# A change to a kernel

A Trainium2 kernel in Tile. Each change is traced through the code before it is run; then its result is given, and at the end why.

## The inputs

From the reference program:

~~~python
D_MODEL = 1024
BATCH = 1
SEQ = 256
DEPTH = 1
CHUNK = 64
HEAD_DIM = 64
N_BRANCH = 4
BRANCH_WIDTH = D_MODEL // N_BRANCH
CONV_WIDTH = 3
SC_WIDTH = BRANCH_WIDTH
SB_HEADS = BRANCH_WIDTH // HEAD_DIM
SB_WIDTH = SB_HEADS * HEAD_DIM
SB_BLOCK = 128
RW_HEADS = BRANCH_WIDTH // HEAD_DIM
RW_WIDTH = RW_HEADS * HEAD_DIM
RW_DECAY_LORA = 64
RW_A_LORA = 64
RW_GATE_LORA = 128
RW_GN_EPS = 64e-5
RW_DECAY_SCALE = math.exp(-0.5)
SG_GROUPS = 4
SG_WIDTH = BRANCH_WIDTH
SG_GROUP_WIDTH = SG_WIDTH // SG_GROUPS
SG_CHUNK = 128
D_FF = ((8 * D_MODEL // 3 + 127) // 128) * 128
RMS_EPS = 1e-6
LN_EPS = 1e-5
SC_OFF = 0
SB_OFF = SC_OFF + 3 * SC_WIDTH
RW_OFF = SB_OFF + 3 * SB_WIDTH
RW_COLS = 3 * RW_WIDTH + RW_DECAY_LORA + RW_A_LORA + RW_GATE_LORA
SG_OFF = RW_OFF + RW_COLS
GATE_OFF = SG_OFF + 2 * SG_WIDTH
IN_COLS = GATE_OFF + N_BRANCH * D_MODEL
N_META = 16
NORM_EPS = 1e-6
SSM_WIDTH = D_MODEL // 2
SSM_GROUP = 16
SSM_GROUPS = SSM_WIDTH // SSM_GROUP
SSM_STATE = 64
def setup_inputs(seed=0):
    out = dict(first_inputs(seed))
    for name, value in second_inputs(seed + 1).items():
        if name != "x":
            out[name + "_2"] = value
    return out
def setup_inputs(seed=0):
    import zlib
    import numpy as np
    out = dict(_drawn_inputs(seed))
    spreads = {}
    factors = {'rw_w2': 2.784,
     'rw_a0': 4.538,
     'rw_k_k': 29.028,
     'rw_k_a': 4.3,
     'rw_gn_g': 4.486,
     'rw_gn_b': 8.0,
     'sg_ln_g': 8.0,
     'sg_ln_b': 46.047,
     'sg_b': 4.116,
     'ssm_a_re_2': 64.0,
     'ssm_a_im_2': 41.152,
     'ssm_log_dt_2': 42.104,
     'ssm_b_re_2': 50.36,
     'ssm_b_im_2': 51.648,
     'ssm_c_re_2': 50.368,
     'ssm_c_im_2': 51.184,
     'ssm_w_glu_2': 9.986,
     'ssm_b_glu_2': 64.0,
     'ml_conv_b_2': 3.068,
     'ml_norm_g_2': 4.722,
     'norm2_g_2': 13.486,
     'final_norm_g_2': 7.885,
     'ml_skip_2': 3.424}
    for name, (base, spread) in spreads.items():
        noise = np.random.default_rng([zlib.crc32(name.encode()), seed]).standard_normal(out[name].shape)
        drawn = base * np.exp(spread * noise) if base else spread * noise
        out[name] = jnp.asarray(drawn.astype(out[name].dtype))
    for name, factor in factors.items():
        out[name] = (out[name] * factor).astype(out[name].dtype)
    return out
~~~

## The kernel

This version passes the check below. Parts that the changes do not touch are left out, as marked.

~~~python
import math
import numpy as np
import concourse.bass as bass
import concourse.tile as tile
from concourse import mybir
F32 = mybir.dt.float32
F32R = mybir.dt.float32r
U32 = mybir.dt.uint32
AF = mybir.ActivationFunctionType
ALU = mybir.AluOpType
AX = mybir.AxisListType
PSUM = bass.MemoryType.PSUM
P = 128
D = 1024
T1 = 256
NM = 16
T2 = T1 + NM
DFF = 2816
NFF = DFF // P
DECAY = math.exp(-0.5)
NE = 128
TOPK = 16
BIG = 1.0e30
NORM_EPS = 1e-6
RW_ORDER = (6, 2, 3, 0, 1, 4, 5, 7)
BR_ORDER = (0, 1, 3, 2)
RATE = 1.3
RATE2 = 2.0
DEBUG = False
def _tiles(w, nts, kts, order):
    k, n = w.shape
    t = w.reshape(k // P, P, n // P, P)[:, :, nts][kts]
    t = t.transpose(2, 0, 1, 3) if order == "nk" else t.transpose(0, 2, 1, 3)
    return t.reshape(-1, P, P)
def _segments():
    k8 = list(range(8))
    segs = [("rw", "w_in", [12 + n for n in RW_ORDER], k8, "nk")]
    segs.append(("sbqk", "w_in", [6, 7, 8, 9], k8, "nk"))
    segs.append(("sbv", "w_in", [10, 11], k8, "kn"))
    segs.append(("sgv", "w_in", [22, 23], k8, "kn"))
    segs.append(("sgu", "w_in", [20, 21], k8, "nk"))
    segs.append(("sc", "w_in", [2, 4, 0, 3, 5, 1], k8, "nk"))
    for b in BR_ORDER:
        m = ("sc_out", "sb_out", "rw_out", "sg_out")[b]
        pair = [(f"gate{b}", "w_in", [24 + b * 8 + n for n in k8], k8, "nk"), (f"br{b}", m, k8, [0, 1], "nk")]
        segs += pair[::-1] if b == BR_ORDER[-1] else pair
    segs.append(("wo", "w_o", k8, k8, "nk"))
    for i in range(NFF + 1):
        if i < NFF:
            segs.append((f"up{i}", "w_up", [i, NFF + i], k8, "nk"))
        if i:
            segs.append((f"dn{i - 1}", "w_down", k8, [i - 1], "kn"))
    w2 = "w_in_2"
    segs.append(("us", w2, [0, 1, 2, 3], k8, "nk"))
    segs.append(("xm", w2, [4 + n for n in k8], k8, "nk"))
    segs.append(("zm0", w2, [12, 13, 14, 15], k8, "kn"))
    segs.append(("zm1", w2, [16, 17, 18, 19], k8, "kn"))
    segs.append(("gs", w2, [20 + n for n in k8], k8, "nk"))
    segs.append(("gm", w2, [28 + n for n in k8], k8, "nk"))
    segs.append(("glu", "ssm_w_glu_2", [0, 1, 2, 3], [0, 1, 2, 3], "nk"))
    segs.append(("so", "w_ssm_out_2", k8, [0, 1, 2, 3], "nk"))
    segs.append(("mo", "w_ml_out_2", k8, k8, "nk"))
    segs.append(("w2", "w_out_2", k8, k8, "nk"))
    segs.append(("pq", "peer_w_q_2", list(range(16)), k8, "nk"))
    return segs
SEGS = _segments()
SEG_BASE = {}
_n = 0
for _s in SEGS:
    SEG_BASE[_s[0]] = _n
    _n += len(_s[2]) * len(_s[3])
N_TILES = _n
N_UNITS = N_TILES // 8
COLS = [
# ... lines 75 to 79 left out
COL = {}
# ... lines 81 to 84 left out
N_COLS = _c
ROWS = [("rw_w0", 256), ("rw_gn_g", 256), ("rw_gn_b", 256), ("sg_ln_g", 256), ("sg_ln_b", 256)]
ROW = {}
# ... lines 88 to 91 left out
N_ROWS = _c
# ... lines 93 to 95 left out
    same = (a // 64) == (b // 64)
# ... lines 97 to 116 left out
def _constants2():
    r = np.arange(P)
    sel = np.zeros((P, 4, P))
    for h in range(4):
        sel[h, h] = 1
    fsel = np.zeros((P, 4))
    fsel[4 + np.arange(4), np.arange(4)] = 1
    out = {"le": r[:, None] <= r[None, :], "le16": r[:, None] <= r[None, :] + NM, "sel": sel.reshape(P, -1), "fsel": fsel}
    return {k: np.asarray(v, np.float32) for k, v in out.items()}
# ... lines 126 to 132 left out
def _s5_layout(one):
    lam = np.stack([one("ssm_a_re_2"), one("ssm_a_im_2"), np.repeat(one("ssm_log_dt_2")[:, None], 64, 1)])
    lam = lam.reshape(3, 16, P).transpose(2, 0, 1).reshape(P, 48)
    bp, cp = np.zeros((P, 2, 16, 32), np.float32), np.zeros((P, 2, 16, 32), np.float32)
    for i, z in enumerate(("re", "im")):
        b, c = one(f"ssm_b_{z}_2"), one(f"ssm_c_{z}_2")
        for g in range(32):
            q, e = g // 2, g % 2
            bp[e * 64:(e + 1) * 64, i, q, e * 16:(e + 1) * 16] = b[g]
            cp[e * 64:(e + 1) * 64, i, q, e * 16:(e + 1) * 16] = c[g].T
    d = np.tile(one("ssm_d_2").reshape(16, 32).T, (4, 1))
    return np.concatenate([lam, bp.reshape(P, -1), cp.reshape(P, -1), d], 1)
def _ml_layout(one):
    def fm(w):
        return w.reshape(8, P, 4).transpose(1, 0, 2).reshape(P, 32)
# ... lines 148 to 157 left out
_CST = _constants()
CST = {}
# ... lines 160 to 163 left out
N_CST = _c
def _layout(x):
    f = {k: np.asarray(v) for k, v in x.items()}
    def one(name):
        a = f[name]
        return a if name.startswith("final_norm_g") else a[0]
    def fm(a):
        n, t = a.shape[1] // P, a.shape[0]
        return np.ascontiguousarray(a.T.reshape(n, P, t).transpose(1, 0, 2))
# ... lines 173 to 192 left out
    def __init__(self, t):
        self.t, self.at = t, 0
    def a(self, *shape):
        n = int(np.prod(shape))
        assert self.at + n <= 4096, self.at + n
        v = self.t[:, self.at:self.at + n]
        self.at += n
        if len(shape) == 2:
            v = v.rearrange("p (a b) -> p a b", a=shape[0])
        elif len(shape) == 3:
            v = v.rearrange("p (a b c) -> p a b c", a=shape[0], b=shape[1])
        return v
def _bc(ap, axis, n):
    v = ap.unsqueeze(axis)
    shape = list(v.shape)
    shape[axis] = n
    return v.to_broadcast(shape)
class _K:
    def __init__(self, ctx, tc, I):
        self.tc, self.nc, self.I = tc, tc.nc, I
        self.misc = ctx.enter_context(tc.tile_pool(name="misc", bufs=1))
        self.bigp = ctx.enter_context(tc.tile_pool(name="big", bufs=8))
        self.g8p = ctx.enter_context(tc.tile_pool(name="g8", bufs=3))
        self.wp = ctx.enter_context(tc.tile_pool(name="w", bufs=4))
        self.dram = ctx.enter_context(tc.tile_pool(name="dram", bufs=1, space=bass.MemoryType.DRAM))
        self.pl = ctx.enter_context(tc.tile_pool(name="pl", bufs=4, space=PSUM))
        self.pd = ctx.enter_context(tc.tile_pool(name="pd", bufs=2, space=PSUM))
        self.src = [I["W"][u] for u in range(N_UNITS)] + [I["U"][i] for i in range(NE)] + [I["V"][i] for i in range(NE)]
        self.raw, self.units, self.done = [], {}, 0
        self.at = -1
        self.bg, self.credit, self.rate = [], 0.0, RATE
        self.half = None
        self.n = 0
    def name(self, s):
        self.n += 1
        return f"{s}{self.n}"
    def big(self, s, dt=F32):
        return _Space(self.bigp.tile([P, 4096], dt, name=self.name(s), tag="big"))
    def g8(self, s, shape=(8, T2), dt=F32):
        return self.g8p.tile([P, *shape], dt, name=self.name(s), tag="g8")
    def ps(self, s):
        return self.pl.tile([P, 512], F32, name=self.name(s), tag="pl")
    def ps2(self, s):
        self.half = None
        return self.pd.tile([P, 1024], F32, name=self.name(s), tag="pd")
    def pm_(self, s):
        if self.half is None:
            t = self.ps2(s)
            self.half = t[:, 512:]
            return t[:, :512]
        t, self.half = self.half, None
        return t
    def load(self, end):
        while len(self.raw) < min(end, len(self.src)):
            raw = self.wp.tile([P, 8, P], F32, name=self.name("wr"), tag="wr", bufs=4)
            self.nc.sync.dma_start(raw, self.src[len(self.raw)])
            self.raw.append(raw)
    def enter(self, u):
        self.at = u
        for v in range(u + 1, u + 4):
            self.load(v)
            self.ahead(v)
        self.load(u + 7)
        self.units.pop(u - 2, None)
        self.tick()
    def ahead(self, end):
        nc = self.nc
        while self.done < min(end, len(self.raw)):
            raw = self.raw[self.done]
            hi = self.wp.tile([P, 8, P], F32R, name=self.name("wh"), tag="wh", bufs=4)
            nc.scalar.copy(hi, raw)
            lo = self.wp.tile([P, 8, P], F32R, name=self.name("wl"), tag="wl", bufs=4)
            nc.vector.tensor_tensor(lo, raw, hi.bitcast(F32), ALU.subtract)
            self.units[self.done] = hi, lo
            self.raw[self.done] = None
            self.done += 1
    def tick(self):
        self.credit = min(self.credit + self.rate, 2 * self.rate)
        for gen in list(self.bg):
            if self.credit <= 0:
                break
            c = next(gen, None)
            if c is None:
                self.bg.remove(gen)
                if DEBUG:
                    print("done", gen.__name__, "at unit", self.at)
            else:
                self.credit -= c
    def start(self, gen):
        self.bg.append(gen)
        return gen
    def finish(self, gen):
        if gen in self.bg:
            n = sum(1 for _ in gen)
            self.bg.remove(gen)
            if DEBUG:
                print("left", gen.__name__, n, "at unit", self.at)
    def stream(self, u):
        if u > self.at:
            self.enter(u)
        return self.units[u]
    def unit(self, i):
        u, j = divmod(i, 8)
        return self.stream(u) + (j,)
    def w(self, seg, i):
        hi, lo, j = self.unit(SEG_BASE[seg] + i)
        return hi[:, j], lo[:, j]
    def mm3(self, out, wh, wl, ah, al, first, last):
        mm = self.nc.tensor.matmul
        mm(out, wh, ah, start=first, stop=False)
        mm(out, wh, al, start=False, stop=False)
        mm(out, wl, ah, start=False, stop=last)
    def lin(self, seg, i0, kt, hi, lo, out):
        for k in range(kt):
            wh, wl = self.w(seg, i0 + k)
            self.mm3(out, wh, wl, hi(k), lo(k), k == 0, k == kt - 1)
    def lin_nat(self, seg, hi, lo, outs, tsl, n2=2, kt=8, i0=0):
        mm = self.nc.tensor.matmul
        for k in range(kt):
            b = SEG_BASE[seg] + i0 + k * n2
            wh, wl, j = self.unit(b)
            rh = wh[:, j:j + n2].rearrange("p a b -> p (a b)")
            rl = wl[:, j:j + n2].rearrange("p a b -> p (a b)")
            for o, s in zip(outs, tsl):
                mm(o, hi(k)[:, s], rh, start=k == 0, stop=False)
                mm(o, hi(k)[:, s], rl, start=False, stop=False)
                mm(o, lo(k)[:, s], rh, start=False, stop=k == kt - 1)
    def split(self, hi, lo, src):
        self.nc.scalar.copy(hi, src)
        self.nc.vector.tensor_tensor(lo, src, hi.bitcast(F32), ALU.subtract)
    def pre(self, hi, lo, x, g):
        self.nc.scalar.activation(hi, x, AF.Copy, scale=g)
        self.nc.vector.scalar_tensor_tensor(lo, x, g, hi.bitcast(F32), ALU.mult, ALU.subtract)
    def square(self, k, x):
        s = self.misc.tile([P, T2], F32, name=self.name("sq"), tag="hn" if k else "rs", bufs=2 if k else 1)[:, :T1]
        self.nc.scalar.activation(s, x, AF.Square)
        if k == 0:
            self.part = [s, None]
        elif k < 7:
            self.nc.gpsimd.tensor_tensor(self.part[0], self.part[0], s, ALU.add)
        else:
            self.part[1] = s
    def rstd(self):
        nc = self.nc
        ms = self.ps("ms")[:, :T1]
        for i, s in enumerate(self.part):
            nc.tensor.matmul(ms, self.ones, s, start=i == 0, stop=i == 1)
        rs = self.misc.tile([P, T2], F32, name=self.name("rs"), tag="rs")
        nc.scalar.activation(rs[:, :T1], ms, AF.Sqrt, bias=self.eps, scale=1.0 / D)
        nc.vector.reciprocal(rs[:, :T1], rs[:, :T1])
        return rs[:, :T1]
    def normed(self, x, g, rs, hi, lo, T):
        for k in range(8):
            h = self.misc.tile([P, T2], F32, name=self.name("hn"), tag="hn", bufs=2)[:, :T]
            self.nc.vector.scalar_tensor_tensor(h, x[:, k], self.cols[:, g + k:g + k + 1], rs, ALU.mult, ALU.mult)
            self.split(hi[:, k, :T], lo[:, k, :T], h)
            yield 0.8
def _prep(K, dump):
    nc, I, cols = K.nc, K.I, K.cols
    g = nc.gpsimd
    act, mm, tp = nc.scalar.activation, nc.tensor.matmul, nc.tensor.transpose
    tt, ts, stt = nc.vector.tensor_tensor, nc.vector.tensor_scalar, nc.vector.scalar_tensor_tensor
    EW, CX, TT, ZZ, BX = (K.big(f"s5{i}") for i in range(5))
# ... lines 356 to 369 left out
    def expand(w, e, dst):
        g.tensor_tensor(dst.rearrange("p (a b) -> p a b", b=4), _bc(w[:, 4 * e:4 * e + 4], 1, 32), _bc(msk, 2, 4), ALU.mult)
    K.s5 = ew, cx, tz, z2, tmp, pw, u4
    K.mlf = TT, M5, mp, nqk, wv, fold, ex, expand
# ... lines 374 to 376 left out
    B = raw[:, 48:1072].rearrange("p (a b c) -> p a b c", a=2, b=16)
    C = raw[:, 1072:2096].rearrange("p (a b c) -> p a b c", a=2, b=16)
# ... lines 379 to 384 left out
    for _ in range(4):
        yield 0.1
    v = [sc[:, i] for i in range(32)]
    dt, rho, th, n, r, sn, cs_, hs, den, kr, ki, u, w = v[:13]
    act(dt, ld, AF.Exp)
    tt(rho, lr, dt, ALU.mult)
    tt(th, li, dt, ALU.mult)
    act(rho, rho, AF.Exp)
    ts(n, th, 1.0 / (2 * math.pi), 12582912.0, ALU.mult, ALU.add)
# ... lines 394 to 402 left out
    act(hs, r, AF.Sin, scale=0.5)
# ... lines 404 to 419 left out
    tt(w, u, li, ALU.mult)
    tt(ki, ki, w, ALU.subtract)
    tt(kr, kr, den, ALU.mult)
    tt(ki, ki, den, ALU.mult)
    yield 0.4
    def cmul(dr, di, xr_, xi, yr, yi, a, b, f):
        f(a, xr_, yr, ALU.mult)
        f(b, xi, yi, ALU.mult)
        f(dr, a, b, ALU.subtract)
        f(a, xr_, yi, ALU.mult)
        f(b, xi, yr, ALU.mult)
        f(di, a, b, ALU.add)
# ... lines 432 to 454 left out
    for _ in range(18):
        yield 0.1
    for i in range(2):
        for q4 in range(4):
            pt = K.ps("pt")
            for j in range(4):
                mm(pt[:, j * P:(j + 1) * P], bx[i][:, 4 * q4 + j].rearrange("p a b -> p (a b)"), K.ident, start=True, stop=True)
            nc.scalar.copy(ew[:, 4 * q4:4 * q4 + 4, i], pt.rearrange("p (a b) -> p a b", a=4))
            yield 0.1
    pk = K.ps("pk")
# ... lines 465 to 492 left out
def _block2(K, X, eps, dump, stop):
    nc, I, cols = K.nc, K.I, K.cols
    g = nc.gpsimd
    act, mm, tp = nc.scalar.activation, nc.tensor.matmul, nc.tensor.transpose
    tt, ts, stt = nc.vector.tensor_tensor, nc.vector.tensor_scalar, nc.vector.scalar_tensor_tensor
    scopy, vcopy = nc.scalar.copy, nc.vector.tensor_copy
    xr = X[:, :, NM:]
    ew, cx, tz, z2, tmp, pw, u4 = K.s5
    y4 = tmp[:, 0:1024].rearrange("p (a b) -> p a b", a=16)
    TT, M5, mp, nqk, wv, fold, ex, expand = K.mlf
    def col(name, i=0):
        return cols[:, COL[name] + i:COL[name] + i + 1]
# ... lines 505 to 507 left out
    M1, M2 = (K.big(f"ml{i}") for i in range(2))
    xp, xc = M1.a(8, 275), M2.a(8, T2)
    us = M2.a(4, 4, 68)
    yv = M1.a(4, T1)
    vx = M5.a(3, 4, 257)
    hb = K.misc.tile([P, 4], F32, name="hbglu")
    ts(hb, cols[:, COL["ssm_b_glu_2"]:COL["ssm_b_glu_2"] + 4], 0.5, None, ALU.mult)
    nc.gpsimd.memset(xp[:, :, 0:3], 0.0)
    dg = K.misc.tile([P, 4, P], F32, name="dg", tag="ix")
# ... lines 517 to 532 left out
    def spread():
        pq = K.ps("pq")
        for j in (2, 3, 0, 1):
            mm(pq[:, j * P:(j + 1) * P], K.ones, dg[:, j], start=True, stop=True)
        scopy(qq[:, NM:], pq[:, 256:512])
        r2b = K.misc.tile([P, T2], F32, name="r2b", tag="rs")[:, :T1]
        scopy(r2b, pq[:, 0:256])
        return r2b
    def residual(r2b):
        for k in range(8):
            stt(xr[:, k], xr[:, k], col("final_norm_g", k), r2b, ALU.mult, ALU.mult)
            yield 0.4
    wait = []
    for n in range(4):
        p = K.ps("us")
        K.lin("us", n * 8, 8, hh, hl, p[:, :T2])
        wait.append((n, p))
        if n == 0:
# ... lines 551 to 553 left out
        if n >= 2:
            for n, p in wait:
                v = lambda z: z.rearrange("p (j t) -> p t j", t=4)
                tt(us[:, n], v(p[:, :T2]), v(qq), ALU.mult)
            wait = []
    def ssm():
        yield 0.1
        du = K.dram.tile([P, 1088], F32, name="du")
# ... lines 562 to 576 left out
        K.bg.sort(key=[ml_, sc, res].index)
        K.e_done = True
# ... lines 579 to 593 left out
        N = 68
        for i, d in enumerate(lv):
            m = len(range(2 * d - 1, N, 2 * d))
            if m:
                yield from step(i, slice(2 * d - 1, N, 2 * d), slice(d - 1, d - 1 + 2 * d * (m - 1) + 1, 2 * d))
        for i, d in reversed(list(enumerate(lv))):
            m = len(range(3 * d - 1, N, 2 * d))
            if m:
                yield from step(i, slice(3 * d - 1, N, 2 * d), slice(2 * d - 1, 2 * d - 1 + 2 * d * (m - 1) + 1, 2 * d))
        for h in range(2):
            p = K.pm_("py")
# ... lines 605 to 612 left out
        dy = K.dram.tile([P, 1024], F32, name="dy")
# ... lines 614 to 622 left out
        K.R1 = K.big("s5r", F32R)
        K.yh, K.yl = K.R1.a(4, T1), K.R1.a(4, T1)
        K.split(K.yh, K.yl, yv)
        yield 1.1
    def xm(n):
        p = K.ps("xm")
        K.lin("xm", n * 8, 8, hh, hl, p[:, :T2])
        tt(xp[:, n, 3:], p[:, :T2], qq, ALU.mult)
        act(xc[:, n], xp[:, n, 3:], AF.Identity, bias=col("ml_conv_b_2", n), scale=col("ml_conv_w_2", 24 + n))
        K.xm = n
    K.xm, K.e_done = -1, False
    KT_ = [(0, P, 0), (P, P, 1), (2 * P, NM, 2)]
    GR = K.misc.tile([P, 4 * T2], F32, name="GR", tag="ix")
    ssq = K.misc.tile([P, 16], F32, name="ssq")
    K.hz_done = False
    def memory():
        for n in range(8):
# ... lines 640 to 642 left out
            for j in range(3):
                stt(c, xp[:, n, j:j + T2], col("ml_conv_w_2", 8 * j + n), c, ALU.mult, ALU.add)
            yield 1.25
            if n % 4 == 3:
                act(xc[:, n - 3:n + 1], xc[:, n - 3:n + 1], AF.Silu)
        dump("xc", xc)
        while not K.e_done:
            yield 0.1
        for t0, w, i in KT_:
            g.memset(vx[:w, i, :, 256:257], 1.0)
        for e in range(8):
# ... lines 654 to 656 left out
            p = K.pm_("pk")
            mm(p[:, :T2], ex[:, e % 2], xc[:, e], start=True, stop=True)
            act(kT[:, e], p[:, :T2], AF.Copy, scale=1.0 / 16)
            p = K.pm_("pv")
            for t0, w, i in KT_:
                mm(p[:w, i * P:(i + 1) * P], xp[:, e, 3 + t0:3 + t0 + w], ex[:, 2], start=True, stop=True)
            o = (e % 2) * P
            scopy(vx[:, 0:2, e // 2, o:o + P], p[:, 0:2 * P].rearrange("p (a b) -> p a b", a=2))
            scopy(vx[:NM, 2, e // 2, o:o + P], p[:NM, 2 * P:3 * P])
        pg = K.pm_("pg")
        for e in range(8):
            mm(pg[:8, :T2], fold[:, 0, e], xc[:, e], start=e == 0, stop=False)
        for e in range(8):
            mm(pg[:8, :T2], fold[:, 1, e], xp[:, e, 3:], start=False, stop=e == 7)
        ga, gl, gB, gM = (GR[:, i * T2:(i + 1) * T2] for i in range(4))
        act(ga[:8], pg[:8, :T2], AF.Identity, bias=mp[:8, 480:481])
        act(gl[:8], ga[:8], AF.Abs)
        act(gl[:8], gl[:8], AF.Exp, scale=-1.0)
        act(gl[:8], gl[:8], AF.Ln, bias=1.0)
        stt(gl[:8], ga[:8], 0.0, gl[:8], ALU.min, ALU.subtract)
        yield 0.4
        pf = K.pm_("pf")
        mm(pf[:4, :T2], cs("fsel")[:8], gl[:8], start=True, stop=True)
        scopy(gB[:4], pf[:4, :T2])
        scan = nc.vector.tensor_tensor_scan
        one = K.ones[:4, 0:1].to_broadcast([4, T2])
        scan(gB[:4], one, gB[:4], 0.0, ALU.mult, ALU.add)
        tt(gl[:4], ga[:4], gB[:4], ALU.subtract)
        scan(gM[:4], one, gl[:4], 0.0, ALU.mult, ALU.max)
        tt(gB[:4], gB[:4], gM[:4], ALU.add)
        act(gB[:4], gB[:4], AF.Exp, scale=-1.0)
        gc = K.misc.tile([P, 20], F32, name="gcol")
        yield 0.4
        pt = K.pm_("pt")
        for t0, w, i in KT_:
            o = (0, 4, 16)[i]
            tp(pt[:w, o:o + 4], gl[:4, t0:t0 + w], K.ident[:4, :4])
        for t in range(2):
            tp(pt[:, 8 + t * 4:12 + t * 4], gB[:4, NM + t * P:NM + (t + 1) * P], K.ident[:4, :4])
        vcopy(gc[:, 0:16], pt[:, 0:16])
        vcopy(gc[:NM, 16:20], pt[:NM, 16:20])
        while not K.hz_done:
            yield 0.1
        act(hz, hz, AF.Copy, bias=0.5, scale=0.5)
        for e in range(8):
            act(xs[:, e], xc[:, e, NM:], AF.Copy, scale=col("ml_skip_2", e))
        K.R2 = K.big("mlr", F32R)
        K.oh, K.ol = oh, ol = K.R2.a(8, T1), K.R2.a(8, T1)
# ... lines 705 to 707 left out
        for h in range(4):
            pm = K.pm_("pM")
            mm(pm[:, :T1], cs("sel")[:4, h * P:(h + 1) * P], gM[:4, NM:], start=True, stop=True)
            for w, m, q in ((w0, pm[:, :T1], gc[:, h:h + 1]), (w1[:, a1:], pm[:, a1:T1], gc[:, 4 + h:5 + h]),
                            (w2[:, a1:], pm[:NM, a2:T1], gc[:NM, 16 + h:17 + h])):
                ts(w, m, q, 0.0, ALU.subtract, ALU.max)
                act(w, w, AF.Exp, scale=-1.0)
            yield 1.0
# ... lines 716 to 718 left out
            p0, p1 = K.pm_("pS"), K.pm_("pS")
            for o, s0, n, t0 in ((p0[:, :T1], 0, P, 0), (p1[:, 0:T1 - a1], P, P, a1), (p1[:NM, 256:256 + NM], 2 * P, NM, a2)):
                for c in range(2):
                    e = 2 * h + c
                    mm(o, kT[:, e, s0:s0 + n], xc[:, e, NM + t0:], start=c == 0, stop=c == 1)
            tt(w0, w0, p0[:, :T1], ALU.mult)
            tt(w1[:, a1:], w1[:, a1:], p1[:, 0:T1 - a1], ALU.mult)
            tt(w2[:, a1:], w2[:, a1:], p1[:NM, 256:256 + NM], ALU.mult)
            yield 1.2
            for t in range(2):
# ... lines 729 to 732 left out
                if t:
                    mm(o, w1[:, q], vx[:, 1, h], start=False, stop=False)
                    mm(o, w2, vx[:NM, 2, h], start=False, stop=True)
                else:
                    mm(o, w1[:NM, q], vx[:NM, 1, h], start=False, stop=True)
                i = t * 4 + h
# ... lines 739 to 751 left out
            for hh_ in (h - 1, h):
                for t in range(2):
                    z = hz[:, t, hh_ * 256:(hh_ + 1) * 256]
                    act(z, z, AF.Copy, scale=ssq[:, t * 4 + hh_:t * 4 + hh_ + 1])
            yield 0.1
            for e in range(2 * h - 2, 2 * h + 2):
                pt = K.pm_("pt")
                for t in range(2):
                    tp(pt[:, t * P:(t + 1) * P], hz[:, t, e * P:(e + 1) * P], K.ident)
                stt(xs[:, e], pt[:, :T1], col("ml_norm_g_2", e), xs[:, e], ALU.mult, ALU.add)
                K.split(oh[:, e], ol[:, e], xs[:, e])
                if e % 2:
                    yield 1.5
        dump("ml", xs)
    K.rate = RATE2
    sc, ml_, res = K.start(ssm()), K.start(memory()), K.start(residual(r2b))
    for n in range(8):
        xm(n)
    if DEBUG:
        print("xm ends", K.at)
    M4 = K.big("ml4")
    cst = M4.a(N_CST2)
    nc.scalar.dma_start(cst, I["cst2"])
    cs = lambda n: cst[:, CST2[n][0]:CST2[n][0] + CST2[n][1]]
    kT = M4.a(8, T2)
    ws = M4.a(640)
    M3 = K.big("ml3")
# ... lines 779 to 785 left out
    K.hz_done = True
    gs, gm = K.g8("gs", (8, T1)), None
    gm = [M.a(T1) for M, m in ((M1, 3), (M2, 3), (M4, 1), (TT, 1)) for _ in range(m)]
    for nm, dst in (("gs", [gs[:, n] for n in range(8)]), ("gm", gm)):
        for n in range(8):
            p = K.ps("g")
            K.lin(nm, n * 8, 8, hr, hlr, p[:, :T1])
            tt(dst[n], p[:, :T1], qq[:, NM:], ALU.mult)
            act(dst[n], dst[n], AF.Tanh, scale=0.5)
    K.finish(sc)
    th = us.rearrange("p n t j -> p (n t j)")[:, :1024].rearrange("p (n t) -> p n t", n=4)
    y2h, y2l = K.R1.a(4, T1), K.R1.a(4, T1)
    for n in range(4):
        p = K.ps("gl")
        K.lin("glu", n * 4, 4, lambda k: K.yh[:, k], lambda k: K.yl[:, k], p[:, :T1])
        z = th[:, n]
        act(z, p[:, :T1], AF.Tanh, bias=hb[:, n:n + 1], scale=0.5)
        act(z, z, AF.Copy, bias=0.5, scale=0.5)
        tt(z, z, yv[:, n], ALU.mult)
        K.split(y2h[:, n], y2l[:, n], z)
    dump("s5", th)
    for n in range(8):
        p = K.ps("so")
        K.lin("so", n * 4, 4, lambda k: y2h[:, k], lambda k: y2l[:, k], p[:, :T1])
        z = gs[:, n].rearrange("p (j t) -> p j t", t=4)
        stt(z, z, 1.0, p[:, :T1].rearrange("p (t j) -> p j t", t=4), ALU.add, ALU.mult)
    K.finish(ml_)
    mh, ml = K.g8("mh", (8, T1), F32R), K.g8("ml", (8, T1), F32R)
    for n in range(8):
        p = K.ps("mo")
        K.lin("mo", n * 8, 8, lambda k: K.oh[:, k], lambda k: K.ol[:, k], p[:, :T1])
        stt(gm[n], gm[n], 1.0, p[:, :T1], ALU.add, ALU.mult)
        tt(gs[:, n], gs[:, n], gm[n], ALU.add)
        K.split(mh[:, n], ml[:, n], gs[:, n])
    K.finish(res)
    K.rate = RATE
    hi0, lo0 = K.big("h0", F32R).a(8, T1), K.g8("lo0", dt=F32R)
    for n in range(8):
        p = K.ps("w2")
        K.lin("w2", n * 8, 8, lambda k: mh[:, k], lambda k: ml[:, k], p[:, :T1])
        stt(xr[:, n], p[:, :T1], 0.5, xr[:, n], ALU.mult, ALU.add)
        K.pre(hi0[:, n], lo0[:, n, :T1], xr[:, n], col("norm2_g_2", n))
        K.square(n, xr[:, n])
    dump("x4", xr)
    K.between = hi0, lo0
CREDIT = 1.45
def _peer(K, X, eps, O, dump, stop):
    nc, I = K.nc, K.I
    g = nc.gpsimd
    act, mm, tp = nc.scalar.activation, nc.tensor.matmul, nc.tensor.transpose
    tt, ts, stt = nc.vector.tensor_tensor, nc.vector.tensor_scalar, nc.vector.scalar_tensor_tensor
    scopy, vcopy = nc.scalar.copy, nc.vector.tensor_copy
    xr = X[:, :, NM:]
    hi0, lo0 = K.between
    h0, l0 = (lambda k: hi0[:, k]), (lambda k: lo0[:, k, :T1])
    hi1, lo1 = K.g8("hh", dt=F32R), K.g8("hl", dt=F32R)
    hh, hl = (lambda k: hi1[:, k, :T1]), (lambda k: lo1[:, k, :T1])
    TA, TB, TC = K.big("tka"), K.big("tkb"), K.big("tkc")
    sc = TA.a(2, 16, P)
    qT = TB.a(16, T1)
    keys = TC.a(16, P)
    nc.scalar.dma_start(keys, I["keysT"])
    ix = K.misc.tile([P, 4 * T2], F32, name="ix", tag="ix")
    iT, jT, gT = (ix[:, i * T1:(i + 1) * T1] for i in range(3))
    slots = {}
    def slot(i):
        if i // 16 not in slots:
            slots[i // 16] = K.big("act").a(16, T1)
        return slots[i // 16]
    def top16(val, idx, src, tmp):
        nc.vector.max(val[:, 0:8], src)
        nc.vector.max_index(idx[:, 0:8], val[:, 0:8], src)
        nc.vector.match_replace(tmp, val[:, 0:8], src, -3.0e38)
        nc.vector.max(val[:, 8:16], tmp)
        nc.vector.max_index(idx[:, 8:16], val[:, 8:16], tmp)
    sv2, si2 = [TC.a(16, 16) for _ in range(2)], [TC.a(16, 16) for _ in range(2)]
    sf = TA.t[:, 0:256].rearrange("p (a b) -> p a b", a=16)
    cv, ci, fa, fb, fi, fj, tmp = (TC.a(P) for _ in range(7))
    sm = TC.a(16)
    def first(t, m):
        top16(sv2[t][:, m], si2[t][:, m].bitcast(U32), sc[:, t, m], tmp)
    def second(t):
        cand = TB.t[:, 0:2048].rearrange("p (h a b) -> p h a b", h=8, a=16)
        eq = TB.t[:, 2048:4096]
        tmp2 = eq[:, 0:256]
        sv, si = sv2[t], si2[t]
        vcopy(sf, si.bitcast(U32))
        v2 = sv.rearrange("p (h e) a -> p h e a", e=2)
        f2 = sf.rearrange("p (h e) a -> p h e a", e=2)
        for h in range(8):
            g.tensor_tensor(cand[:, h], _bc(v2[:, h, 0], 2, 16), _bc(v2[:, h, 1], 1, 16), ALU.add)
        yield 0.3
        cv8 = cv.rearrange("p (h k) -> p h k", h=8)
        ci8 = ci.rearrange("p (h k) -> p h k", h=8)
        for h in range(8):
            top16(cv8[:, h], ci8[:, h].bitcast(U32), cand[:, h].rearrange("p a b -> p (a b)"), tmp2)
            yield 1.8
        tt(fi.rearrange("p (h k) -> p h k", h=8), cv8, _bc(cv8[:, :, 0], 2, 16), ALU.subtract)
        act(fi, fi, AF.Exp)
        f8 = fi.rearrange("p (h k) -> p h k", h=8)
        nc.vector.tensor_reduce(sm[:, 0:8], f8, AX.X, ALU.add)
        nc.vector.reciprocal(sm[:, 0:8], sm[:, 0:8])
        tt(f8, f8, _bc(sm[:, 0:8], 2, 16), ALU.mult)
        yield 0.6
        pt = K.ps("pt")
        tp(pt[:, 0:P], fi, K.ident)
        vcopy(fb, ci.bitcast(U32))
        ts(fa, fb, 1.0 / 16, -0.46875, ALU.mult, ALU.add)
        ts(fa, fa, 12582912.0, -12582912.0, ALU.add, ALU.add)
        stt(fb, fa, -16.0, fb, ALU.mult, ALU.add)
        yield 2.0
        for e, (f, o) in enumerate(((fa, fi), (fb, fj))):
            e3 = eq.rearrange("p (s a) -> p s a", a=16)
            tt(e3, _bc(f, 2, 16), _bc(K.iota[:, 0:16], 1, P), ALU.is_equal)
            for h in range(8):
                eh = e3[:, h * 16:(h + 1) * 16]
                g.tensor_tensor(eh, eh, _bc(f2[:, h, e], 1, 16), ALU.mult)
            nc.vector.tensor_reduce(o, e3, AX.X, ALU.add)
            yield 4.5
        for e, o in enumerate((fi, fj)):
            tp(pt[:, (e + 1) * P:(e + 2) * P], o, K.ident)
        q = slice(t * P, (t + 1) * P)
        for a, d in enumerate((gT, iT, jT)):
            vcopy(d[:, q], pt[:, a * P:(a + 1) * P])
        yield 0.8
    count = [0, 0]
    def onehot(q):
        t0 = 4 * q
        tt(ring[:, :, 2], _bc(K.iota, 1, 4), _bc(iT[:, t0:t0 + 4], 2, P), ALU.is_equal)
        for e in range(4):
            g.tensor_scalar(ring[:, e, 0], K.iota, jT[:, t0 + e:t0 + e + 1], None, ALU.is_equal)
            act(ring[:, e, 1], ring[:, e, 2], AF.Copy, scale=gT[:, t0 + e:t0 + e + 1])
    def gates():
        onehot(0)
        yield 1.5
        for q in range(64):
            if q % 2 == 0:
                pg = K.ps2("pG")
            for e in range(4):
                o = pg[:, (q % 2 * 4 + e) * P:(q % 2 * 4 + e + 1) * P]
                mm(o, ring[:, e, 0], ring[:, e, 1], start=True, stop=True)
            if q < 63:
                onehot(q + 1)
            if q % 2:
                n = count[1]
                v = pg.rearrange("p (t i) -> p i t", t=8)
                for s in range(8):
                    a, b = 16 * s, 16 * s + 16
                    m = min(max(n, a), b)
                    d = slot(a)[:, :, 4 * q - 4:4 * q + 4]
                    if m > a:
                        tt(d[:, :m - a], d[:, :m - a], v[:, a:m], ALU.mult)
                    if m < b:
                        scopy(d[:, m - a:], v[:, m:b])
                count[0] = 4 * (q + 1)
            yield 1.4
    wait = []
    for n in range(16):
        p = K.ps("q")
        raw = n < 6
        if n == 6:
            K.finish(nrm)
            ring = K.g8("ring", (4, 3, P))
        K.lin("pq", n * 8, 8, h0 if raw else hh, l0 if raw else hl, p[:, :T1])
        wait.append((n, p[:, :T1]))
        if n == 1:
            rs = K.rstd()
            nrm = K.start(K.normed(xr, COL["norm2_g_2"], rs, hi1, lo1, T1))
        if n == 0:
            continue
        for m, p in wait:
            if m < 6:
                tt(qT[:, m], p, rs, ALU.mult)
            else:
                scopy(qT[:, m], p)
        wait = []
        if n % 4 == 3:
            for t in range(2):
                p = K.ps("s")
                for j in range(4):
                    m = n - 3 + j
                    mm(p[:, j * P:(j + 1) * P], qT[:, m, t * P:(t + 1) * P], keys[:, m], start=True, stop=True)
                scopy(sc[:, t, n - 3:n + 1], p.rearrange("p (a b) -> p a b", a=4))
        if n >= 4:
            first(n % 2, (n - 4) // 2)
    def background():
        for m in range(6, 16):
            for t in range(2):
                first(t, m)
                yield 1.25
        for t in range(2):
            yield from second(t)
        yield from gates()
    bg = background()
    credit = 0.0
    for i in range(NE):
        uh, ul = K.stream(N_UNITS + i)
        p = K.ps("U")
        for k in range(8):
            K.mm3(p[:, :T1], uh[:, k], ul[:, k], hh(k), hl(k), k == 0, k == 7)
        d = slot(i)[:, i % 16]
        n = count[0]
        if n:
            a = K.misc.tile([P, T2], F32, name=K.name("ga"), tag="rs")
            act(a[:, :n], p[:, :n], AF.Gelu_apprx_tanh)
            tt(d[:, :n], d[:, :n], a[:, :n], ALU.mult)
        if n < T1:
            act(d[:, n:], p[:, n:T1], AF.Gelu_apprx_tanh)
        count[1] = i + 1
        credit += CREDIT
        while credit > 0:
            c = next(bg, None)
            if c is None:
                credit = -1e9
            else:
                credit -= c
                if DEBUG:
                    print("tile", i, "step", c, "tokens", count[0])
    for _ in bg:
        pass
    acc = [[K.pm_("acc") for _ in range(2)] for _ in range(2)]
    for t in range(2):
        for k in range(8):
            o = acc[t][k // 4][:, (k % 4) * P:(k % 4 + 1) * P]
            mm(o, xr[:, k, t * P:(t + 1) * P], K.ident, start=k % 4 == 0, stop=False, skip_group_check=True)
    wr = K.g8("wring", (4, 2, T1), F32R)
    fg, out = K.g8("fing", (D,)), K.g8("out", (2, D))
    nc.scalar.dma_start(fg, I["fing"].to_broadcast([P, D]))
    ss = K.misc.tile([P, 8], F32, name="ss")
    ts(ss[:, 7:8], slot(NE - 1)[:, 15, 0:1], 0.0, NORM_EPS * NORM_EPS, ALU.mult, ALU.add)
    act(ss[:, 7:8], ss[:, 7:8], AF.Sqrt)
    def weigh(i):
        K.split(wr[:, i % 4, 0], wr[:, i % 4, 1], slot(i)[:, i % 16])
    def gather(i, t):
        vh, vl = K.stream(N_UNITS + NE + i)
        q = slice(t * P, (t + 1) * P)
        for w, vs in ((wr[:, i % 4, 0], (vh, vl)), (wr[:, i % 4, 1], (vh,))):
            for c in range(2):
                for j, v in enumerate(vs):
                    mm(acc[t][c], w[:, q], v[:, 4 * c:4 * c + 4].rearrange("p a b -> p (a b)"), start=False,
                       stop=i == NE - 1 and len(vs) == 1, skip_group_check=True)
    for i in range(2):
        weigh(i)
    for i in range(NE):
        if i + 2 < NE:
            weigh(i + 2)
        gather(i, 0)
        if i < NE - 2:
            gather(i, 1)
    for i in (NE - 2, NE - 1):
        gather(i, 1)
    for t in range(2):
        st = ss[:, 4 * t:4 * t + 4]
        for c in range(2):
            q = slice(c * 512, (c + 1) * 512)
# ... lines 1041 to 1044 left out
        nc.vector.reciprocal(st[:, 2:3], st[:, 2:3])
        act(out[:, t, 0:512], out[:, t, 0:512], AF.Copy, scale=st[:, 2:3])
        nc.sync.dma_start(O["out"][t * P:(t + 1) * P, 0:512], out[:, t, 0:512])
        ts(out[:, t, 512:], out[:, t, 512:], st[:, 2:3], None, ALU.mult)
        nc.scalar.dma_start(O["out"][t * P:(t + 1) * P, 512:], out[:, t, 512:])
def trainium_kernel(ctx, tc, I, O, dump=None, stop=None):
    nc = tc.nc
    K = _K(ctx, tc, I)
    dump = dump or (lambda n, a: None)
    act, stt, tt, ts = nc.scalar.activation, nc.vector.scalar_tensor_tensor, nc.vector.tensor_tensor, nc.vector.tensor_scalar
    mm, tp = nc.tensor.matmul, nc.tensor.transpose
    vcopy, scopy = nc.vector.tensor_copy, nc.scalar.copy
    X = K.misc.tile([P, 8, T2], F32, name="X")
    xr = X[:, :, NM:]
    eye2 = K.misc.tile([P, 3 * P], F32, name="eye2")
# ... lines 1060 to 1063 left out
    nc.sync.dma_start(eye2, I["eye"])
    ident, K.ones, K.iota = eye2[:, :P], eye2[:, P:2 * P], eye2[:, 2 * P:]
    K.ident = ident
    K.cols = cols = K.misc.tile([P, N_COLS], F32, name="cols")
    nc.scalar.dma_start(cols, I["cols"])
    eps = K.misc.tile([P, 2], F32, name="eps")
    nc.vector.memset(eps[:, 0:1], 1e-6)
    nc.vector.memset(eps[:, 1:2], 64e-5)
    meta = K.misc.tile([P, 8, NM], F32, name="meta")
    g2 = K.misc.tile([P, 8, 2], F32, name="g2")
    nc.gpsimd.memset(g2, 1.0)
    K.eps = eps[:, 0:1]
    def col(name, i=0):
        return cols[:, COL[name] + i:COL[name] + i + 1]
# ... lines 1078 to 1088 left out
    h0, l0 = (lambda k: hi0[:, k]), (lambda k: lo0[:, k])
    hi1, lo1 = K.g8("hh", dt=F32R), K.g8("hl", dt=F32R)
    hh, hl = (lambda k: hi1[:, k, :T1]), (lambda k: lo1[:, k, :T1])
    A, B1, B2, B3 = K.big("wsA"), K.big("wsB"), K.big("wsC"), K.big("wsD")
    cst = A.a(N_CST)
    nc.scalar.dma_start(cst, I["cst"])
    def cs(name):
        o, w = CST[name]
        return cst[:, o:o + w]
    rows = A.a(N_ROWS)
    nc.scalar.dma_start(rows, I["rows"].to_broadcast([P, N_ROWS]))
    def row(name, p=P):
        w = dict(ROWS)[name]
        return rows[:p, ROW[name]:ROW[name] + w]
    small = A.a(1024)
    nc.scalar.dma_start(small, I["small"])
    YF = K.big("ysplit", F32R)
# ... lines 1106 to 1108 left out
    nc.scalar.dma_start(sgb[0:1], I["sgb"])
    zz = K.g8("zz")
    nc.gpsimd.memset(zz[:, :, 0:1], 0.0)
    zp = B1.a(8, T1)
    omu = B1.a(8)
    ts(omu, cols[:, COL["rw_mu"]:COL["rw_mu"] + 8], -1.0, 1.0, ALU.mult, ALU.add)
    def shift(n, p):
        tt(zz[:, n, 1:T1 + 1], p, rs, ALU.mult)
        act(zp[:, n], zz[:, n, 1:T1 + 1], AF.Copy, scale=omu[:, n:n + 1])
        stt(zp[:, n], zz[:, n, 0:T1], col("rw_mu", n), zp[:, n], ALU.mult, ALU.add)
    wait = []
    for j, n in enumerate(RW_ORDER):
        p = K.ps("z")
        K.lin("rw", j * 8, 8, h0, l0, p[:, :T1])
        wait.append((n, p[:, :T1]))
        if j == 1:
            rs = K.rstd()
            nrm = K.start(K.normed(xr, COL["mix_norm_g"], rs, hi1, lo1, T1))
        if j:
            for w in wait:
# ... lines 1129 to 1131 left out
    def rwkv():
# ... lines 1133 to 1141 left out
        act(sg, pL, AF.Tanh, scale=0.5)
        act(sg, sg, AF.Copy, bias=0.5, scale=0.5)
        ha0 = B1.a(2)
        ts(ha0, cols[:, COL["rw_a0"]:COL["rw_a0"] + 2], 0.5, None, ALU.mult)
        ra = B2.a(2, T1)
        pa = K.pm_("pa")
        for c in range(2):
            mm(pa[:, c * T1:(c + 1) * T1], small[64:, c * P:(c + 1) * P], zp[64:, 6], start=True, stop=True)
            act(ra[:, c], pa[:, c * T1:(c + 1) * T1], AF.Tanh, bias=ha0[:, c:c + 1], scale=0.5)
        act(ra, ra, AF.Copy, bias=0.5, scale=0.5)
        gg = B1.a(2, 256)
        act(txw, zp[:, 7], AF.Tanh, scale=0.5)
        act(txw, txw, AF.Copy, bias=0.5, scale=0.5)
        kk, tmp = B2.a(2, T1), B2.a(2, T1)
        for c in range(2):
# ... lines 1157 to 1205 left out
        AB = [B3.a(4, 128) for _ in range(2)]
        AK = [B3.a(4, 128) for _ in range(2)]
# ... lines 1208 to 1236 left out
        for src, dst in ((zv, vn), (bt, bn), (kt, kn)):
            yield 0.3
            pt = K.pm_("pt")
            for c in range(2):
                for t in range(2):
                    tp(pt[:, t * 256 + c * P:t * 256 + (c + 1) * P], src[:, c, t * P:(t + 1) * P], ident)
            scopy(dst.rearrange("p a b -> p (a b)"), pt)
        pb = K.pm_("pb")
        for t in range(2):
# ... lines 1246 to 1278 left out
        S, SP = B1.a(2, 128), B1.a(2, 64)
# ... lines 1280 to 1282 left out
        for ch in range(4):
            yield 0.9
            t, cp = ch // 2, (ch % 2) * 64
            q = slice(cp, cp + 64)
            ix = lambda h: (h % 2, t * 2 + h // 2)
            pr = K.pm_("pr")
            for c in range(2):
                if ch:
                    mm(pr[q, c * 128:c * 128 + 128], ar[:, c, ch, 0:64], S[:, c], start=True, stop=False)
                for h in (2 * c, 2 * c + 1):
                    p, i = ix(h)
                    mm(pr[q, hs(h)], AK[p][q, i, 0:64], vn[q, t, hs(h)], start=ch == 0, stop=ch == 0 or h % 2 == 1)
            scopy(Rr[q, t], pr[q, :256])
            yield 0.1
            pu = K.pm_("pu")
            for h in range(4):
                p, i = ix(h)
                mm(pu[q, hs(h)], Zm[q, p * 4 + i], Rr[q, t, hs(h)], start=True, stop=True)
            scopy(Uu[q, t], pu[q, :256])
# ... lines 1302 to 1310 left out
            for c in range(2):
                if ch:
                    mm(py[q, c * 128:c * 128 + 128], ar[:, c, ch, 64:128], S[:, c], start=True, stop=False)
                for h in (2 * c, 2 * c + 1):
                    p, i = ix(h)
                    mm(py[q, hs(h)], AK[p][q, i, 64:128], vn[q, t, hs(h)], start=ch == 0, stop=False)
                    mm(py[q, hs(h)], AB[p][q, i, 64:128], Uu[q, t, hs(h)], start=False, stop=ch == 0 or h % 2 == 1)
            if ch < 3:
                for h in range(4):
# ... lines 1320 to 1323 left out
                    if ch:
                        ts(SP[z, c], sd, pc, None, ALU.mult)
                        stt(sd, psn[z, c * 64:c * 64 + 64], pc, SP[z, c], ALU.mult, ALU.add)
                    else:
                        ts(sd, psn[z, c * 64:c * 64 + 64], pc, None, ALU.mult)
            scopy(yn.rearrange("p (t h) c -> p t (h c)", t=2)[q, t], py[q, :256])
# ... lines 1330 to 1333 left out
        ts(st[:, 0:8], st[:, 0:8], 1.0 / 64, None, ALU.mult)
        tt(yn, yn, _bc(st[:, 0:8], 2, 64), ALU.subtract)
        yield 1.3
        tt(sq, yn, yn, ALU.mult)
# ... lines 1338 to 1350 left out
        yield 1.2
        pt = K.pm_("pyt")
        for c in range(2):
            for t in range(2):
                tp(pt[:, c * T1 + t * P:c * T1 + (t + 1) * P], yf[:, t, c * P:(c + 1) * P], ident)
        K.split(yh[:, 4:6], yl[:, 4:6], pt.rearrange("p (a b) -> p a b", a=2))
        dump("y_c", (yh, yl, 4))
    rw = K.start(rwkv())
# ... lines 1359 to 1361 left out
    for n in range(4):
        p = K.ps("q")
        K.lin("sbqk", n * 8, 8, h0, l0, p[:, :T1])
        stt(qk[:, n], p[:, :T1], 0.125 if n < 2 else 1.0, rs, ALU.mult, ALU.mult)
    K.finish(nrm)
    po = [K.ps("v"), K.ps("v")]
# ... lines 1368 to 1370 left out
    def stick():
# ... lines 1372 to 1394 left out
        for h in range(4):
# ... lines 1396 to 1398 left out
            mm(pc[:, P:256], K.ones, sp[:, h, 256:384], start=False, stop=True)
            tt(zm[:, h], zm[:, h], pc[:, :384], ALU.subtract)
            act(zm[:, h], zm[:, h], AF.Exp)
        yield 0.5
# ... lines 1403 to 1422 left out
    def spatial():
        st = C.a(2, 8)
        for t in range(2):
# ... lines 1426 to 1429 left out
            nc.vector.reciprocal(st[:, t, 7:8], st[:, t, 7:8])
            ts(gv[:, t], gv[:, t], st[:, t, 6:7], st[:, t, 7:8], ALU.subtract, ALU.mult)
            yield 1.2
        tt(gv, gv, _bc(row("sg_ln_g"), 1, 2), ALU.mult)
# ... lines 1434 to 1465 left out
    hgb = K.misc.tile([P, 32], F32, name="hgb")
    ts(hgb, cols[:, COL["gate_b"]:COL["gate_b"] + 32], 0.5, None, ALU.mult)
    chains = {1: sb, 2: rw, 3: sgc}
    def gate(b, n, g):
        p = K.ps("g")
        K.lin(f"gate{b}", n * 8, 8, hh, hl, p[:, :T1])
        act(g, p[:, :T1], AF.Tanh, bias=hgb[:, b * 8 + n:b * 8 + n + 1], scale=0.5)
    def branch(b, n, o):
        K.lin(f"br{b}", n * 2, 2, lambda k: yh[:, 2 * b + k], lambda k: yl[:, 2 * b + k], o)
# ... lines 1475 to 1500 left out
    F = K.big("ffn")
    FR = K.big("ffnr", F32R)
# ... lines 1503 to 1542 left out
    def down(i, done=None):
        a, b = uh[i % 4]
        for n in range(8):
            wh, wl = K.w(f"dn{i}", n)
            o = acc[n // 2][:, (n % 2) * T1:(n % 2 + 1) * T1]
            mm(o, wh, a, start=i == 0 and n % 2 == 0, stop=False, skip_group_check=True)
            mm(o, wh, b, start=False, stop=False, skip_group_check=True)
            mm(o, wl, a, start=False, stop=i == NFF - 1 and n % 2 == 1, skip_group_check=True)
            if done and n % 2:
                done(n // 2)
# ... lines 1553 to 1558 left out
    hmeta = K.misc.tile([P, 8, NM], F32, name="hmeta")
    gg = K.misc.tile([P, 8], F32, name="gg")
    qq = K.misc.tile([P, T2], F32, name="qq")
    rr = K.misc.tile([P, 16], F32, name="rr")
# ... lines 1563 to 1567 left out
    msum = K.misc.tile([P, NM], F32, name="msum")
# ... lines 1569 to 1576 left out
    def residual(m):
        q = slice(2 * m, 2 * m + 2)
        tt(xr[:, q], acc[m].rearrange("p (a b) -> p a b", a=2), xr[:, q], ALU.add)
        for n in (2 * m, 2 * m + 1):
            K.pre(hi0[:, n, NM:], lo0[:, n, NM:], xr[:, n], gg[:, n:n + 1])
        act(sq[:, q], xr[:, q], AF.Square)
    down(NFF - 1, residual)
    dump("x2", xr)
    K.between = sq, g2, rr, qq, hi0, lo0
# ... lines 1586 to 1589 left out
def kernel(**inputs):
# ... lines 1591 to 1595 left out
    I = {k[3:]: nc.dram_tensor(k, v.shape, mybir.dt.from_np(v.dtype), kind="ExternalInput").ap() for k, v in arrays.items()}
    O = {"out": nc.dram_tensor("out_0", (T1, D), F32, kind="ExternalOutput").ap()}
# ... lines 1598 to 1603 left out
~~~

## The check

Each version is built for the chip and then run in the instruction-level simulator with its race detector on. The run must end, and the outputs must be finite and agree with the reference within bounds. A version can fail by a data race, a semaphore race, a deadlock, NaN or inf, wrong values, a read of memory that it has not written, or a refusal by the build. The simulator fills memory that was never written with NaN and refuses most reads of bytes that still belong to an earlier tile. Tile gives a tile its slot at its first write; tiles of one tag take their slots in the order in which the code first writes them, while other ready work may be reordered; a deadlock over slots is found when the kernel is built.

## Change 1, to the kernel above

~~~diff
--- before.py
+++ after.py
@@ -5,6 +5,7 @@
 from concourse import mybir
 F32 = mybir.dt.float32
 F32R = mybir.dt.float32r
+F16 = mybir.dt.float16
 U32 = mybir.dt.uint32
 AF = mybir.ActivationFunctionType
 ALU = mybir.AluOpType
@@ -26,7 +27,7 @@
 BR_ORDER = (0, 1, 3, 2)
 RATE = 1.3
 RATE2 = 2.0
-DEBUG = False
+DEBUG = True
 def _tiles(w, nts, kts, order):
     k, n = w.shape
     t = w.reshape(k // P, P, n // P, P)[:, :, nts][kts]
@@ -829,6 +830,8 @@
     dump("x4", xr)
     K.between = hi0, lo0
 CREDIT = 1.45
+ACT_TOKENS = 2
+GP = 4
 def _peer(K, X, eps, O, dump, stop):
     nc, I = K.nc, K.I
     g = nc.gpsimd
@@ -846,7 +849,7 @@
     keys = TC.a(16, P)
     nc.scalar.dma_start(keys, I["keysT"])
     ix = K.misc.tile([P, 4 * T2], F32, name="ix", tag="ix")
-    iT, jT, gT = (ix[:, i * T1:(i + 1) * T1] for i in range(3))
+    iT, jT, gh, gl = (ix[:, i * T1:(i + 1) * T1] for i in range(4))
     slots = {}
     def slot(i):
         if i // 16 not in slots:
@@ -905,27 +908,39 @@
         for e, o in enumerate((fi, fj)):
             tp(pt[:, (e + 1) * P:(e + 2) * P], o, K.ident)
         q = slice(t * P, (t + 1) * P)
-        for a, d in enumerate((gT, iT, jT)):
+        for a, d in ((1, iT), (2, jT)):
             vcopy(d[:, q], pt[:, a * P:(a + 1) * P])
+        ts(half, pt[:, 0:P], 16384.0, None, ALU.mult)
+        vcopy(gh[:, q], half)
+        stt(gl[:, q], pt[:, 0:P], 16384.0, gh[:, q], ALU.mult, ALU.subtract)
         yield 0.8
     count = [0, 0]
     def onehot(q):
-        t0 = 4 * q
-        tt(ring[:, :, 2], _bc(K.iota, 1, 4), _bc(iT[:, t0:t0 + 4], 2, P), ALU.is_equal)
         for e in range(4):
-            g.tensor_scalar(ring[:, e, 0], K.iota, jT[:, t0 + e:t0 + e + 1], None, ALU.is_equal)
-            act(ring[:, e, 1], ring[:, e, 2], AF.Copy, scale=gT[:, t0 + e:t0 + e + 1])
-    def gates():
-        onehot(0)
-        yield 1.5
-        for q in range(64):
+            c = 4 * q + e
+            i_, j_, h_, l_ = (z[:, c:c + 1] for z in (iT, jT, gh, gl))
+            r = ring[:, q % 2, e]
+            g.tensor_scalar(r[:, 0], iota, j_, 1.0 / 16384, ALU.is_equal, ALU.mult)
+            if e < ACT_TOKENS:
+                ts(r[:, 2], iota, i_, None, ALU.is_equal)
+                act(r[:, 1], r[:, 2], AF.Copy, scale=h_)
+                act(r[:, 2], r[:, 2], AF.Copy, scale=l_)
+            else:
+                ts(r[:, 1], iota, i_, h_, ALU.is_equal, ALU.mult)
+                ts(r[:, 2], iota, i_, l_, ALU.is_equal, ALU.mult)
+    def gates(t):
+        for q in range(32 * t, 32 * t + 2):
+            onehot(q)
+            yield 0.5
+        for q in range(32 * t, 32 * t + 32):
             if q % 2 == 0:
                 pg = K.ps2("pG")
             for e in range(4):
                 o = pg[:, (q % 2 * 4 + e) * P:(q % 2 * 4 + e + 1) * P]
-                mm(o, ring[:, e, 0], ring[:, e, 1], start=True, stop=True)
-            if q < 63:
-                onehot(q + 1)
+                for w in (1, 2):
+                    mm(o, ring[:, q % 2, e, 0], ring[:, q % 2, e, w], start=w == 1, stop=w == 2)
+            if q % 32 < 30:
+                onehot(q + 2)
             if q % 2:
                 n = count[1]
                 v = pg.rearrange("p (t i) -> p i t", t=8)
@@ -945,7 +960,10 @@
         raw = n < 6
         if n == 6:
             K.finish(nrm)
-            ring = K.g8("ring", (4, 3, P))
+            ring8 = K.g8("ring").rearrange("p a b -> p (a b)")
+            ring = ring8[:, :1536].bitcast(F16).rearrange("p (s e w k) -> p s e w k", s=2, e=4, w=3)
+            iota, half = (ring8[:, 1536 + 64 * i:1600 + 64 * i].bitcast(F16) for i in range(2))
+            vcopy(iota, K.iota)
         K.lin("pq", n * 8, 8, h0 if raw else hh, l0 if raw else hl, p[:, :T1])
         wait.append((n, p[:, :T1]))
         if n == 1:
@@ -968,17 +986,27 @@
                 scopy(sc[:, t, n - 3:n + 1], p.rearrange("p (a b) -> p a b", a=4))
         if n >= 4:
             first(n % 2, (n - 4) // 2)
+    def select(t):
+        for m in range(6, 16):
+            first(t, m)
+            yield 1.25
+        yield from second(t)
+    late = select(1)
     def background():
-        for m in range(6, 16):
-            for t in range(2):
-                first(t, m)
-                yield 1.25
-        for t in range(2):
-            yield from second(t)
-        yield from gates()
+        yield from select(0)
+        for c in gates(0):
+            yield c
+            c = next(late, None)
+            if c is not None:
+                yield c
+        yield from late
+        yield from gates(1)
     bg = background()
     credit = 0.0
     for i in range(NE):
+        if i == 79:
+            for _ in late:
+                pass
         uh, ul = K.stream(N_UNITS + i)
         p = K.ps("U")
         for k in range(8):
@@ -986,9 +1014,9 @@
         d = slot(i)[:, i % 16]
         n = count[0]
         if n:
-            a = K.misc.tile([P, T2], F32, name=K.name("ga"), tag="rs")
+            a = K.misc.tile([P, T2], F32, name=K.name("ga"), tag="hn", bufs=2)
             act(a[:, :n], p[:, :n], AF.Gelu_apprx_tanh)
-            tt(d[:, :n], d[:, :n], a[:, :n], ALU.mult)
+            (g.tensor_tensor if i % GP else tt)(d[:, :n], d[:, :n], a[:, :n], ALU.mult)
         if n < T1:
             act(d[:, n:], p[:, n:T1], AF.Gelu_apprx_tanh)
         count[1] = i + 1
~~~

### Trace

1. Hunks in order.
 - `F16` is added, and `DEBUG` turns on prints only.
 - `ACT_TOKENS` and `GP` are new constants.
 - `ix` now gives four slices: `iT, jT, gh, gl`.
 - `second` writes `half`, `gh` and `gl` from `pt`.
 - `onehot` writes an F16 ring of 2 x 4 x 3 x 128. `gates(t)` covers 32 values of q with two matmuls per token.
 - The ring moves into a full g8 tile, together with `iota` and `half`.
 - `background` becomes `select(0)`, then `gates(0)` alternated with `late = select(1)`, then `gates(1)`.
 - At `i == 79`, `late` is drained.
 - `ga` moves to tag `hn`, and its product goes mostly to gpsimd.

2. Sizes. `ix` holds 4*272 = 1088 columns and four slices take 1024. The g8 tile has 8*272 = 2176 columns. 1536 F32 columns are 3072 F16 elements, which equals 2*4*3*128. `iota` and `half` are 64 columns each, 128 F16 elements, ending at 1664. All fit. `vcopy(iota, K.iota)` runs at n == 6, before any `onehot`, and `half` is written by `ts(half, pt...)` before `vcopy(gh[:, q], half)` reads it.

3. Operands. The gpsimd ops read `iota`, `jT`, `d` and `a`, all in SBUF, so the no-PSUM rule of the Trainium skill's PSUM page holds. The ALU computes in fp32. 1/16384 is 2^-14, a normal fp16 number, and the softmax weights times 16384 are at most 16384, within fp16 range. The product of the two scales is 1, and hi plus lo keeps the weight. Each pair of matmuls into `o` is `start=w == 1, stop=w == 2`, contiguous in issue order, so another token's start in the same bank cannot cut an open sum.

4. Ring reuse. `onehot(q+2)` writes slot q%2 after the matmuls of q, inside the half of 32. `gates(1)` begins with `onehot(32)` and `onehot(33)`, after q = 31. The last q with an `onehot` is 29, giving 31. Closed by `if q % 32 < 30`.

5. Does selecting t = 1 late spoil shared scratch? `sf` is columns 0:256 of TA, over `sc[:, 0, 0:2]`, which the earlier `first(0, ...)` calls have finished with. `sc[:, 1]` starts at column 2048. `cv`, `ci`, `fi` and TB belong to `second(0)` until `select(0)` ends, and `late` starts only after that. Values are safe here.

6. Credit. `select(0)` costs 12.5 + 0.3 + 14.4 + 0.6 + 2.0 + 9.0 + 0.8 = 39.6. At 1.45 a tile it ends near tile 27. `late` has 10 + 1 + 8 + 1 + 1 + 2 + 1 = 24 yields, taken one per gate yield. Both together reach about 39.6 + 39.6 + 31.8 = 111, near tile 76. So the drain at 79 finds little or nothing left. The generator is suspended when drained, so there is no re-entry.

7. Why 79: the `big` tag has 8 slots. TA, TB and TC hold three. `h0` is last read at n = 5. That leaves five for "act" tiles, enough for `slot(i)` up to i = 79; `act5` at i = 80 needs one of the three. The question is whether `act5` is first written only at 80.

8. The unchanged body of `gates` answers it: `for s in range(8)`, `d = slot(a)[:, :, 4 * q - 4:4 * q + 4]`, and `if m < b: scopy(d[:, m - a:], v[:, m:b])`. At the first odd q, q = 1, with n near 29, this has m = a for s = 2..7, so it copies into all of `act2` to `act7`. Those tiles are first written near tile 29, not at 80. In the version before, both `second` calls were over by then, TA, TB and TC were free, and eight act tiles filled eight slots. Now eight act tiles plus three scratch tiles ask for eleven.

9. Can the scheduler run `late` past the blocked copy and free TA? The `first(1, m)` steps for m = 6..15 and the top16 rounds touch only TA, TB and TC, so they may go ahead. `second(1)` then takes `pt = K.ps("pt")` and `tp(pt[:, 0:P], fi, K.ident)`. The reduce `nc.vector.tensor_reduce(o, e3...)` into `fi` must follow that transpose. The e = 1 round rewrites `eq` only after that reduce, and its `g.tensor_tensor(eh, eh, _bc(f2[:, h, e]...))` reads `sf` in TA. So TA, TB and TC are all held until `pt` is written.

10. `pt` comes in tag `pl` after every U tile up to that point. It is the 21st late step, by which time `gates(0)` has reached about q = 18. The first pG cannot be released until its copies into `act5` to `act7` run. Tag `pd` has two slots, so the third pG (q = 4) waits. Then U tiles issued after q = 5 have n = 24, and `d[:, :n] * a[:, :n]` needs the copies from that third pG. Their `a` tiles stay in tag `hn`, which has 2 slots. The next `act(a...)` cannot run, its `p` stays, and the four `pl` slots fill. Many tiles lie between q = 5 and q = 18 (each gate-and-late pair costs 2.65 or more, about two tiles). `pt` therefore never gets its slot.

11. The cycle: `scopy` into `act5` waits for TA, TB or TC; those wait for `pt`; `pt` waits for the U tiles ahead of it in `pl`; those wait for the third pG; that waits for the first pG, whose last readers include that `scopy`. No reordering of independent work opens it.

12. The remaining move: `ga` on `hn` shares only with `normed`, finished by `K.finish(nrm)` at n = 6, and `square`, whose parts `rstd` has read. The `acc` halves are taken after `for _ in bg`. Neither adds a fault.

13. Weighing: numbers, shapes and operands close, while slot demand on `big` exceeds 8 as soon as `gates(0)` begins with the scratch still live. The drain at 79 guards only the later use. The forecast is a deadlock over slots, found when the kernel is built.

Verdict before the run: it deadlocks (chance of passing: 5 in 100).

### Result

The version deadlocked.

~~~text
DeadlockException: Deadlock detected!
Tile fing1682_15402 (needed by I-15404, InstDMACopy from kernel.py::1041) is waiting for a slot of tag 'g8' of pool 'g8' (bufs=3); all of that tag's slots are held by hh941_8338, hl942_8339, ring983_8598.
Tile act1164_10264 (needed by I-10265, InstTensorCopy from kernel.py::954) is waiting for a slot of tag 'big' of pool 'big' (bufs=8); all of that tag's slots are held by act1033_9036, act1098_9638, act1161_10258, act1162_10260, act1163_10262, tka943_8340, tkb944_8341, tkc945_8342.
Tile pG1198_10549 (needed by I-10550, InstMatmult from kernel.py::941) is waiting for a slot of tag 'pd' of pool 'pd' (bufs=2); all of that tag's slots are held by pG1152_10142, pG1177_10345.
Tile ga1219_10772 (needed by I-10773, InstActivation from kernel.py::1018) is waiting for a slot of tag 'hn' of pool 'misc' (bufs=2); all of that tag's slots are held by ga1208_10674, ga1213_10714.
Tile U1239_10951 (needed by I-10952, InstMatmult from kernel.py::303) is waiting for a slot of tag 'pl' of pool 'pl' (bufs=4); all of that tag's slots are held by U1218_10747, U1223_10787, U1228_10853, U1233_10893.
Tile wh1246_11060 (needed by I-11061, InstTensorCopy from kernel.py::264) is waiting for a slot of tag 'wh' of pool 'w' (bufs=4); all of that tag's slots are held by wh1225_10847, wh1230_10887, wh1236_10945, wh1241_11020.
Tile wr1248_11064 (needed by I-11065, InstDMACopy from kernel.py::249) is waiting for a slot of tag 'wr' of pool 'w' (bufs=4); all of that tag's slots are held by wr1227_10851, wr1232_10891, wr1238_10949, wr1243_11024.
If the tiles on a line above must be live at the same time, raise bufs= for their tag or give some of them another tag.
  line 1626, in kernel: with tile.TileContext(nc) as tc:
~~~

## Trying a fix

Steps 8 to 11 found it: act1164 is act5, waiting at line 954 on `big`, held by act0 to act4 and tka943, tkb944, tkc945; pG1198, ga1219 and U1239 queue behind. All of `late` must precede `gates(0)`: eight slots cannot hold eleven tiles.

~~~diff
--- before.py
+++ after.py
@@ -995,10 +995,6 @@
     def background():
         yield from select(0)
-        for c in gates(0):
-            yield c
-            c = next(late, None)
-            if c is not None:
-                yield c
         yield from late
+        yield from gates(0)
         yield from gates(1)
     bg = background()
~~~

Both selections cost 79.2 and end near tile 55, before 79. Scratch and act0 to act3 then hold seven slots; act4 takes the eighth, and act5 to act7 wait only on finished scratch work. Gates add 91.6, so all ends near tile 118. The fp16 ring, split weights and gpsimd products stay; `half` and `hn` reuse add no cycle. What remains is that the deadlock hid the numerical result and race checks. Chance of passing: 87 in 100.

The patched version passed the check.

The run confirms that the patched version ends and meets the bounds in the simulator, though it was not run on a chip. The patch cures the fault and gives up the overlap of `select(1)` with `gates(0)`. "All of `late` must precede `gates(0)`" is too strong: `onehot(0)`, `onehot(1)` and the first pair's matmuls write no act tile. By the credits, the drain `if i == 79` now finds `late` finished and could go. No run tested the other hunks singly.

## Why change 1 failed

The rule is from the code and the message: a slot is taken at first write, a tile beyond `bufs` waits there for a release, and the build deadlocks when that release depends on work that is itself held up by the wait. The same act loop stands in the passing kernel. It was protected there because both `second` calls preceded `gates()`, so the three scratch tiles had no use left and could give up their slots to the eight act tiles.

On a chip. The build stops while the instructions are being ordered, so no program exists and nothing reaches a chip.

The trace in hindsight. The forecast was right. Step 8 decided it, with steps 9 to 11 closing the cycle.

Step 8, "with n near 29" and "first written near tile 29": the body of q = 1 is reached after 39.6 + 6.15 = 45.75 of credit, which needs 32 tiles, so n = 32 after i = 31. `act2` still has m = a there.

Step 10, "each gate-and-late pair costs 2.65 or more": pairs with the 0.3 and 0.6 steps cost 1.7 and 2.0. About 37 credits, 25 tiles, still lie between q = 5 and q = 18.

Step 13, "as soon as `gates(0)` begins": the demand on `big` passes eight only at the copies of q = 1, since the two `onehot` calls and the body of q = 0 write no act tile.

The failing build does not settle the arithmetic in steps 2 to 4; the patched version keeps those lines and passes.

To carry over. When a change interleaves two phases that used to follow each other, count the slots of each tag over the phases now live together, at the first write of every tile, including a loop that touches all tiles at once. Then check whether freeing the scratch needs a slot of a tag already queued behind the blocked write.
